# Transformer block with windowed attention, pooling branch and mixture of experts

A Trainium2 kernel in Tile, and a series of changes to it. Each change is traced through the code, then its result is given.

The kernel runs one transformer block for 512 tokens: modulated normalisation, attention over neighbouring blocks and 256 context rows, a pooling branch, a gated merge, and a 32-expert layer with top-4 routing. Most large matrix products split both operands into a rounded `F32R` high part and a low part, and `mm3` sums three of the four products in PSUM. Most large SBUF tiles live in the single-buffered tags of `sp` and are reused from phase to phase, `wk` holds rotating work tiles, and `cp` holds constants and small lasting tables. The attention loop interleaves the generators `att_a` and `att_b`, so one block's scores are traced alongside the previous block's value product. Data dependences between tiles, and the release of a slot before the next tile of its tag is written, order the engines.

## The inputs

The reference program's inputs, by name, type and shape:

~~~text
x: float32 [1, 512, 1024]
c: float32 [1, 1024]
ctx: float32 [1, 256, 1024]
c_ctx: float32 [1024]
w_ada: float32 [1, 1024, 6144]
b_ada: float32 [1, 6144]
norm1_g: float32 [1, 1024]
norm2_g: float32 [1, 1024]
w_in: float32 [1, 1024, 4608]
b_in: float32 [1, 4608]
attn_sink: float32 [1, 16]
w_pool: float32 [1, 4, 256, 256]
pool_scale: float32 [1, 1024]
w_attn_br: float32 [1, 1024, 1024]
w_pool_br: float32 [1, 1024, 1024]
w_out: float32 [1, 1024, 1024]
w_router: float32 [1, 1024, 32]
b_router: float32 [1, 32]
w_gu: float32 [1, 32, 1024, 2048]
b_gu: float32 [1, 32, 2048]
w_down: float32 [1, 32, 1024, 1024]
b_down: float32 [1, 32, 1024]
final_g: float32 [1024]
~~~

## The kernel

This version passes the check below.

~~~python
from contextlib import ExitStack
import numpy as np
import concourse.bass as bass
import concourse.tile as tile
from concourse import mybir
from concourse._compat import with_exitstack
F32 = mybir.dt.float32
F32R = mybir.dt.float32r
BF = mybir.dt.bfloat16
I32 = mybir.dt.int32
U32 = mybir.dt.uint32
AF = mybir.ActivationFunctionType
ALU = mybir.AluOpType
AX = mybir.AxisListType
P = 128
D = 1024
L = 512
LC = 256
KT = D // P
NT = L // P
NTC = LC // P
HD = 64
NKV = 4
GRP = 4
SCALE = HD ** -0.5
EPS = 1e-5
NE = 32
TOPK = 4
LIMIT = 7.0
ALPHA = 1.702
BIG = 4096.0
NEG = -1e30
POOL_W = (2, 4, 8, 16)
PAD = 8
OQ, OK, OV, OU, OGA, OGP = 0, 1024, 1280, 1536, 2560, 3584
R_C, R_CC, R_N1, R_PS, R_BIN, R_BADA, R_END = 0, 8, 16, 24, 32, 68, 84
def shape_constants():
    pos = np.arange(L)
    row = (pos // 64).astype(np.float32)
    col = (pos % 64).astype(np.float32)
    inv = np.float32(10000.0) ** (-np.arange(16, dtype=np.float32) / np.float32(16))
    inv = inv.astype(np.float32)
    cos = np.zeros((P, L), np.float32)
    sin = np.zeros((P, L), np.float32)
    for p in range(P):
        d = p % HD
        ang = ((row if d < 32 else col) * inv[d % 16]).astype(np.float32)
        cos[p] = np.cos(ang.astype(np.float64))
        sin[p] = np.sin(ang.astype(np.float64)) * (-1.0 if d % 32 < 16 else 1.0)
    cinv = np.zeros((4, L), np.float32)
    for g, w in enumerate(POOL_W):
        lo = np.clip(pos - w // 2, 0, L)
        hi = np.clip(pos + w // 2, 0, L)
        cinv[g] = np.float32(1.0) / (hi - lo).astype(np.float32)
    return np.concatenate([cos, sin], axis=1), cinv
@with_exitstack
def body(ctx, tc, x, c, cx, c_ctx, w_ada, b_ada, norm1_g, norm2_g, w_in, b_in, attn_sink, w_pool,
         pool_scale, w_attn_br, w_pool_br, w_out, w_router, b_router, w_gu, b_gu, w_down, b_down,
         final_g, rope_t, cinv_t, out, dbg=None):
    nc = tc.nc
    dbg = dbg or {}
    pe, dve, act, pool = nc.tensor, nc.vector, nc.scalar, nc.gpsimd
    x = x[0]
    cx = cx[0]
    w_ada, w_in, w_pool = w_ada[0], w_in[0], w_pool[0]
    w_attn_br, w_pool_br, w_out, w_router = w_attn_br[0], w_pool_br[0], w_out[0], w_router[0]
    w_gu, b_gu, w_down, b_down = w_gu[0], b_gu[0], w_down[0], b_down[0]
    out = out[0]
    cp = ctx.enter_context(tc.tile_pool(name="cp", bufs=1))
    sp = ctx.enter_context(tc.tile_pool(name="sp", bufs=1))
    wk = ctx.enter_context(tc.tile_pool(name="wk", bufs=1))
    ps = ctx.enter_context(tc.tile_pool(name="ps", bufs=1, space=bass.MemoryType.PSUM))
    dp = ctx.enter_context(tc.tile_pool(name="dp", bufs=1, space=bass.MemoryType.DRAM))
    def slot(i, shape, dt, name):
        return sp.tile(shape, dt, tag=f"s{i}", name=name)
    def wa(shape, dt, name):
        return wk.tile(shape, dt, tag="wa", bufs=2, name=name)
    def wb(shape, dt, name):
        return wk.tile(shape, dt, tag="wb", bufs=5, name=name)
    def small(shape, dt, name, bufs=4):
        return wk.tile(shape, dt, tag=f"sm_{name}", bufs=bufs, name=name)
    def ps_s(name):
        return ps.tile([P, 1024], F32, tag="S", bufs=2, name=name)
    def ps_b(tag, name):
        return ps.tile([P, 512], F32, tag=tag, bufs=2 if tag == "PT" else 1, name=name)
    rr = {"i": 0}
    def ps_any(name):
        rr["i"] += 1
        tag = ("PT", "PV", "PT", "PJ")[rr["i"] % 4]
        return ps_b(tag, name)
    def split(hi, lo, raw, eng="act"):
        if eng == "act":
            act.copy(hi, raw)
        elif eng == "pool":
            pool.tensor_copy(hi, raw)
        else:
            dve.tensor_copy(hi, raw)
        dve.tensor_sub(lo, raw, hi.bitcast(F32))
    def mm3(o, lh, ll, rh, rl, n, last=True, first=True):
        k = 0
        for i in range(n):
            for a, b in ((lh, rh), (ll, rh), (lh, rl)):
                pe.matmul(o, a(i), b(i), start=first and k == 0, stop=last and k == 3 * n - 1)
                k += 1
    jp = cp.tile([P, P], I32, name="jp")
    pool.iota(jp, pattern=[[1, P]], base=0, channel_multiplier=-1)
    ident = cp.tile([P, P], F32, name="ident")
    dve.tensor_scalar(ident, jp, 0.0, None, op0=ALU.is_equal)
    vec = wb([R_END, P], F32, "vec")
    for r, ap in ((R_C, c[0]), (R_CC, c_ctx), (R_N1, norm1_g[0]), (R_PS, pool_scale[0]),
                  (R_BIN, b_in[0]), (R_BADA, b_ada[0, 0:2048])):
        n = ap.shape[0] // P
        nc.sync.dma_start(vec[r:r + n, :], ap.rearrange("(r p) -> r p", p=P))
    xt = [slot((6, 7, 16)[i], [P, 2, D], F32, f"xt{i}") for i in range(3)]
    for i in range(3):
        src = x if i < 2 else cx
        r0 = i * 256 if i < 2 else 0
        nc.sync.dma_start(xt[i], src[r0:r0 + 256].rearrange("(t p) n -> p t n", p=P))
    pv = ps_b("PJ", "vecT")
    pe.transpose(pv[:, :R_END], vec, ident[:R_END, :R_END])
    col = cp.tile([P, R_END], F32, name="col")
    act.copy(col, pv[:, :R_END])
    sil = cp.tile([P, KT, 2], F32, name="sil")
    sg = cp.tile([P, 2 * KT], F32, name="sg")
    act.activation(sg, col[:, 0:16], AF.Sigmoid)
    dve.tensor_mul(sil.rearrange("p k s -> p s k"), sg.rearrange("p (s k) -> p s k", s=2),
                   col[:, 0:16].rearrange("p (s k) -> p s k", s=2))
    ss = cp.tile([P, 6], F32, name="ss")
    rs = cp.tile([P, 6], F32, name="rs")
    half = cp.tile([P, 6], F32, name="half")
    pool.memset(half, -0.5)
    def rsqrt(o, s, n, nm):
        v = small([P, 6], F32, "rv", 2)
        t = small([P, 6], F32, "rt", 2)
        dve.tensor_scalar(v[:, :n], s, 1.0 / D, EPS, op0=ALU.mult, op1=ALU.add)
        pool.tensor_tensor(o, v[:, :n], half[:, :n], op=ALU.pow)
        dve.tensor_mul(t[:, :n], o, o)
        dve.tensor_mul(t[:, :n], t[:, :n], v[:, :n])
        dve.tensor_scalar(t[:, :n], t[:, :n], -0.5, 1.5, op0=ALU.mult, op1=ALU.add)
        dve.tensor_mul(o, o, t[:, :n])
    for i in range(3):
        for j in range(2):
            jk = wa([P, D], F32, "junk")
            act.activation(jk, xt[i][:, j, :], AF.Square, accum_out=ss[:, 2 * i + j:2 * i + j + 1])
        rsqrt(rs[:, 2 * i:2 * i + 2], ss[:, 2 * i:2 * i + 2], 2, f"n1_{i}")
        for j in range(2):
            dve.tensor_scalar(xt[i][:, j, :], xt[i][:, j, :], rs[:, 2 * i + j:2 * i + j + 1], None,
                              op0=ALU.mult)
    hx = [[slot(2 * v + i, [P, 4, L], F32R, f"hx{v}{i}") for i in range(2)] for v in range(2)]
    hc = [slot(4 + v, [P, KT, LC], F32R, f"hc{v}") for v in range(2)]
    def hxa(v):
        return lambda k: hx[v][k // 4][:, k % 4, :]
    mod = cp.tile([P, 16, 2], F32, name="mod")
    sca = cp.tile([P, KT, 2], F32, name="sca")
    for j in range(4):
        for part in (1, 0):
            c0 = part * D + j * 256
            raw = slot((9, 10, 13, 14)[(2 * j + part) % 4], [P, KT, 256], F32, "wada")
            nc.sync.dma_start(raw, w_ada[:, c0:c0 + 256].rearrange("(k p) n -> p k n", p=P))
            pm = ps_any("ada")
            for k in range(KT):
                pe.matmul(pm[0:2, 0:256], sil[:, k, :], raw[:, k, :], start=k == 0, stop=k == KT - 1)
            mrow = wb([2, 256], F32, "mrow")
            act.copy(mrow, pm[0:2, 0:256])
            pm2 = ps_any("adaT")
            for m in range(2):
                pe.transpose(pm2[:, 2 * m:2 * m + 2], mrow[:, m * P:(m + 1) * P], ident[0:2, 0:2])
            r = part * KT + 2 * j
            dve.tensor_add(mod[:, r:r + 2, :], pm2[:, 0:4].rearrange("p (m s) -> p m s", s=2),
                           col[:, R_BADA + r:R_BADA + r + 2, None].to_broadcast([P, 2, 2]))
        k0 = 2 * j
        dve.scalar_tensor_tensor(sca[:, k0:k0 + 2, :], mod[:, KT + k0:KT + k0 + 2, :], 1.0,
                                 col[:, R_N1 + k0:R_N1 + k0 + 2, None].to_broadcast([P, 2, 2]),
                                 op0=ALU.add, op1=ALU.mult)
        for k in (k0, k0 + 1):
            pt = ps_s("hT")
            for i in range(6):
                pe.transpose(pt[:, i * P:(i + 1) * P], xt[i // 2][:, i % 2, k * P:(k + 1) * P], ident)
            th = wb([P, L], F32, "th")
            act.activation(th, pt[:, 0:L], AF.Identity, bias=mod[:, k, 0:1], scale=sca[:, k, 0:1])
            dve.tensor_copy(hxa(0)(k), th)
            dve.tensor_sub(hxa(1)(k), th, hxa(0)(k).bitcast(F32))
            tcx = wb([P, LC], F32, "tcx")
            act.activation(tcx, pt[:, L:L + LC], AF.Identity, bias=mod[:, k, 1:2],
                           scale=sca[:, k, 1:2])
            dve.tensor_copy(hc[0][:, k, :], tcx)
            dve.tensor_sub(hc[1][:, k, :], tcx, hc[0][:, k, :].bitcast(F32))
    if "hT" in dbg:
        for v in range(2):
            for i in range(2):
                nc.sync.dma_start(dbg["hT"][v, :, 4 * i:4 * i + 4, 0:L], hx[v][i].bitcast(F32))
            nc.sync.dma_start(dbg["hT"][v, :, :, L:], hc[v].bitcast(F32))
        return
    ring = {"r": 0}
    RD = (9, 10)
    def load_w(src, name):
        raw = slot(RD[ring["r"] % len(RD)], [P, KT, 256], F32, name)
        ring["r"] += 1
        nc.sync.dma_start(raw, src.rearrange("(k p) n -> p k n", p=P))
        return raw
    def hw(shape, dt, name):
        return wk.tile(shape, dt, tag="hw", bufs=4, name=name)
    def halves(raw, m, eng="act"):
        hi = hw([P, KT, P], F32R, "whi")
        lo = hw([P, KT, P], F32R, "wlo")
        split(hi, lo, raw[:, :, m * P:(m + 1) * P], eng)
        return (lambda k: hi[:, k, :]), (lambda k: lo[:, k, :])
    identb = cp.tile([P, P], BF, name="identb")
    pool.tensor_copy(identb, ident)
    mprev = cp.tile([P, P], BF, name="mprev")
    dve.tensor_scalar(mprev, jp, 0.0, NEG, op0=ALU.is_lt, op1=ALU.mult)
    mnext = cp.tile([P, P], BF, name="mnext")
    dve.tensor_scalar(mnext, jp, 0.0, NEG, op0=ALU.is_gt, op1=ALU.mult)
    onesf = cp.tile([P, P], F32, name="onesf")
    pool.memset(onesf, 1.0)
    ones1 = onesf[0:1, :]
    sink = cp.tile([P, 16], F32, name="sink")
    nc.sync.dma_start(sink, bass.AP(tensor=attn_sink.tensor, offset=attn_sink.offset, ap=[[0, P], [1, 16]]))
    nsink = cp.tile([P, 16], F32, name="nsink")
    dve.tensor_scalar(nsink, sink, -1.0, None, op0=ALU.mult)
    rope = slot("17a", [P, 2 * L], F32, "rope")
    vc = slot("17b", [P, NTC, NKV, P], F32R, "vc")
    nc.sync.dma_start(rope, rope_t)
    bv = cp.tile([1, 256], F32, name="bv")
    nc.sync.dma_start(bv, b_in[0:1, OV:OV + 256])
    swap = [(i + 16) % 32 for i in range(32)]
    def bcol(off, m):
        return col[:, R_BIN + off // P + m:R_BIN + off // P + m + 1]
    def roped(pt, off, m, nm):
        t = wb([P, L], F32, "rope_t")
        act.activation(t, pt, AF.Identity, bias=bcol(off, m), scale=1.0)
        t2 = wb([P, L], F32, "rope_s")
        dve.stream_shuffle(t2, t, swap)
        pool.tensor_mul(t, t, rope[:, 0:L])
        dve.tensor_mul(t2, t2, rope[:, L:])
        dve.tensor_add(t, t, t2)
        return t
    kkx = [slot(13 + v, [P, NKV, L], F32R, f"kkx{v}") for v in range(2)]
    kkc = slot(15, [P, 2, NKV, LC], F32R, "kkc")
    vx = slot(16, [P, NT, NKV, P], F32R, "vx")
    raw = load_w(w_in[:, OK:OK + 256], "wk_")
    for m in range(2):
        wh, wl = halves(raw, m)
        pt = ps_s("kps")
        mm3(pt[:, 0:L], wh, wl, hxa(0), hxa(1), KT)
        mm3(pt[:, L:L + LC], wh, wl,
            lambda k: hc[0][:, k, :], lambda k: hc[1][:, k, :], KT)
        kr = roped(pt[:, 0:L], OK, m, "k")
        kc = wb([P, LC], F32, "kc")
        act.activation(kc, pt[:, L:L + LC], AF.Identity, bias=bcol(OK, m), scale=1.0)
        for par in range(2):
            g = 2 * m + par
            r = slice(par * 64, par * 64 + 64)
            ro = slice(64 - par * 64, 128 - par * 64)
            for src, hi, lo in ((kr, kkx[0][:, g, :], kkx[1][:, g, :]),
                                (kc, kkc[:, 0, g, :], kkc[:, 1, g, :])):
                act.copy(hi[r], src[r])
                act.copy(hi[ro], src[r])
                dve.tensor_sub(lo[r], src[r], hi[r].bitcast(F32))
                dve.tensor_sub(lo[ro], src[r], hi[r].bitcast(F32))
    raw = load_w(w_in[:, OV:OV + 256], "wv_")
    wh, wl = slot(6, [P, KT, 256], F32R, "wvh"), slot(7, [P, KT, 256], F32R, "wvl")
    for i in range(2):
        k = slice(4 * i, 4 * i + 4)
        split(wh[:, k], wl[:, k], raw[:, k])
    for t in range(NT + NTC):
        if t < NT:
            lh, ll = [(lambda k, v=v: hxa(v)(k)[:, t * P:(t + 1) * P]) for v in range(2)]
            dst = vx[:, t]
        else:
            lh, ll = [(lambda k, v=v: hc[v][:, k, (t - NT) * P:(t - NT + 1) * P]) for v in range(2)]
            dst = vc[:, t - NT]
        pt = ps_any("vps")
        pe.matmul(pt[:, 0:256], ones1, bv, start=True, stop=False)
        mm3(pt[:, 0:256], lh, ll, lambda k: wh[:, k, :], lambda k: wl[:, k, :], KT, first=False)
        pv4 = pt[:, 0:256].rearrange("p (g d) -> p g d", g=NKV)
        act.copy(dst[:, :, 0:HD], pv4)
        dve.tensor_sub(dst[:, :, HD:P], pv4, dst[:, :, 0:HD].bitcast(F32))
    def q_proj(g):
        raw = load_w(w_in[:, OQ + g * 256:OQ + g * 256 + 256], "wq_")
        qs = slot(18 + g % 2, [P, GRP, L], F32R, "qs")
        for m in range(2):
            wh, wl = halves(raw, m)
            pt = ps_b("PJ", "qps")
            mm3(pt, wh, wl, hxa(0), hxa(1), KT)
            qr = roped(pt, OQ, 2 * g + m, "q")
            for par in range(2):
                hd = 2 * m + par
                r = slice(par * 64, par * 64 + 64)
                ro = slice(64 - par * 64, 128 - par * 64)
                act.copy(qs[r, hd, :], qr[r])
                dve.tensor_sub(qs[ro, hd, :], qr[r], qs[r, hd, :].bitcast(F32))
        return qs
    def att_a(g, n, qs):
        lo_b, hi_b = max(n - 1, 0), min(n + 1, NT - 1)
        nl = hi_b - lo_b + 1
        W = LC + nl * P
        prob = wk.tile([P, GRP, 640], F32, tag="wa", bufs=2, name="prob")
        den = small([P, GRP], F32, "den")
        nm = small([P, GRP], F32, "nm")
        es = small([P, GRP], F32, "es")
        for h in range(GRP):
            hd = GRP * g + h
            S = ps_s("S")
            qa = qs[:, h, n * P:(n + 1) * P]
            pe.matmul(S[:, 0:LC], qa, kkc[:, 0, g, :], start=True, stop=False)
            pe.matmul(S[:, 0:LC], qa, kkc[:, 1, g, :], start=False, stop=True)
            for a, b in ((0, min(2, nl)), (2, nl)):
                if a >= b:
                    continue
                o = S[:, LC + a * P:LC + b * P]
                ks = slice((lo_b + a) * P, (lo_b + b) * P)
                pe.matmul(o, qa, kkx[0][:, g, ks], start=True, stop=False)
                for blk in range(a, b):
                    if lo_b + blk != n:
                        pe.matmul(S[:, LC + blk * P:LC + (blk + 1) * P], identb,
                                  mprev if lo_b + blk < n else mnext, start=False, stop=False)
                pe.matmul(o, qa, kkx[1][:, g, ks], start=False, stop=True)
            nmh = nm[:, h:h + 1]
            dve.reduce_max(nmh, S[:, 0:W], axis=AX.X)
            dve.tensor_scalar(nmh, nmh, -SCALE, nsink[:, hd:hd + 1], op0=ALU.mult, op1=ALU.min)
            act.activation(prob[:, h, 0:W], S[:, 0:W], AF.Exp, bias=nmh, scale=SCALE,
                           accum_out=den[:, h:h + 1])
            act.activation(es[:, h:h + 1], sink[:, hd:hd + 1], AF.Exp, bias=nmh, scale=1.0)
            pool.tensor_add(den[:, h:h + 1], den[:, h:h + 1], es[:, h:h + 1])
            dve.reciprocal(den[:, h:h + 1], den[:, h:h + 1])
            pool.tensor_scalar(prob[:, h, 0:W], prob[:, h, 0:W], den[:, h:h + 1], None, op0=ALU.mult)
            yield
        yield prob
    def att_b(g, n, prob, at):
        lo_b, hi_b = max(n - 1, 0), min(n + 1, NT - 1)
        nk = NTC + hi_b - lo_b + 1
        o = ps_b("PV", "pv")
        for j in range(nk):
            tp = ps_b("PT", "tp")
            for h in range(GRP):
                pe.transpose(tp[:, h * P:(h + 1) * P], prob[:, h, j * P:(j + 1) * P], ident)
            ph = wk.tile([P, L], F32R, tag="ph", bufs=3, name="ph")
            pl = wk.tile([P, L], F32R, tag="pl", bufs=3, name="pl")
            split(ph, pl, tp)
            vv = vc[:, j, g, :] if j < NTC else vx[:, lo_b + j - NTC, g, :]
            pe.matmul(o, vv, ph, start=j == 0, stop=False)
            pe.matmul(o, vv, pl, start=False, stop=j == nk - 1)
            yield
        tv = wk.tile([64, L], F32, tag="tv", bufs=1, name="tv")
        act.copy(tv, o[64:128, :])
        ot = wk.tile([P, 2, P], F32, tag="ot", bufs=1, name="ot")
        o4 = o.rearrange("p (m e q) -> p e m q", e=2, q=P)
        t4 = tv.rearrange("p (m e q) -> p e m q", e=2, q=P)
        for par in range(2):
            dve.tensor_add(ot[par * 64:par * 64 + 64], o4[0:64, par], t4[:, par])
        split(at[:, 0, :, n * P:(n + 1) * P], at[:, 1, :, n * P:(n + 1) * P], ot)
        yield
    def zip_run(a, b):
        res = None
        live = [t for t in (a, b) if t is not None]
        while live:
            for t in list(live):
                try:
                    r = next(t)
                    if r is not None:
                        res = r
                except StopIteration:
                    live.remove(t)
        return res
    at = []
    qcur = q_proj(0)
    qnext = None
    prob = None
    prev = None
    for u in range(4 * NKV + 1):
        g, n = divmod(u, 4)
        if u < 4 * NKV:
            if n == 0:
                at.append(slot(4 + g, [P, 2, 2, L], F32R, f"at{g}"))
                if g:
                    qcur = qnext
            if n == 1 and g + 1 < NKV:
                qnext = q_proj(g + 1)
        nxt = zip_run(att_a(g, n, qcur) if u < 4 * NKV else None,
                      att_b(prev[0], prev[1], prob, at[prev[0]]) if prev else None)
        prob, prev = nxt, (g, n)
    qs = qcur
    if "kk" in dbg:
        for v in range(2):
            nc.sync.dma_start(dbg["kk"][v, :, :, 0:L], kkx[v].bitcast(F32))
            nc.sync.dma_start(dbg["kk"][v, :, :, L:], kkc[:, v].bitcast(F32))
            nc.sync.dma_start(dbg["vx"], vx.bitcast(F32))
            nc.sync.dma_start(dbg["vc"], vc.bitcast(F32))
            nc.sync.dma_start(dbg["qs"], qs.bitcast(F32))
    if "at" in dbg:
        for g in range(NKV):
            nc.sync.dma_start(dbg["at"][g], at[g].bitcast(F32))
        return
    def bc_row(ap1d, n):
        return bass.AP(tensor=ap1d.tensor, offset=ap1d.offset, ap=[[0, P], [1, n]])
    inv = [slot(("17a", "17b")[i], [P, 2, L], F32, "inv") for i in range(2)]
    for i in range(2):
        nc.sync.dma_start(inv[i].rearrange("p g l -> p (g l)"),
                          bass.AP(tensor=cinv_t.tensor, offset=cinv_t.offset + 2 * i * L, ap=[[0, P], [1, 2 * L]]))
    po = []
    for g, w in enumerate(POOL_W):
        raw = load_w(w_in[:, OU + g * 256:OU + (g + 1) * 256], "wu_")
        wpr = wk.tile([P, 2, 256], F32, tag="pl", bufs=3, name="wpr")
        nc.sync.dma_start(wpr, w_pool[g].rearrange("(k p) n -> p k n", p=P))
        wph = wk.tile([P, 2, 256], F32R, tag="ph", bufs=3, name="wph")
        wpl = wk.tile([P, 2, 256], F32R, tag="pl", bufs=3, name="wpl")
        split(wph, wpl, wpr)
        df = slot(18 + g % 2, [P, 2, 2, L], F32R, "diff")
        for m in range(2):
            wh, wl = halves(raw, m)
            pt = ps_any("ups")
            mm3(pt, wh, wl, hxa(0), hxa(1), KT)
            buf = wa([P, 3, L + 2 * PAD], F32, "ubuf")
            up = buf[:, 0]
            pool.memset(up[:, 0:PAD], 0.0)
            pool.memset(up[:, PAD + L:], 0.0)
            act.activation(up[:, PAD:PAD + L], pt, AF.Identity, bias=bcol(OU, 2 * g + m), scale=1.0)
            cur, d, i = up, 1, 0
            a0 = PAD - w // 2
            while d < w:
                d *= 2
                nxt = buf[:, 1 + i % 2]
                n = L + w - d
                pool.tensor_add(nxt[:, a0:a0 + n], cur[:, a0:a0 + n], cur[:, a0 + d // 2:a0 + d // 2 + n])
                cur = nxt
                i += 1
            mean = cur[:, a0:a0 + L]
            dve.tensor_mul(mean, mean, inv[g // 2][:, g % 2, :])
            dve.tensor_sub(mean, mean, up[:, PAD:PAD + L])
            split(df[:, 0, m, :], df[:, 1, m, :], mean)
        pg = slot(13 + g, [P, 2, 2, L], F32R, f"po{g}")
        po.append(pg)
        for m in range(2):
            ms = slice(m * P, (m + 1) * P)
            pt = ps_any("mixps")
            mm3(pt, lambda k: wph[:, k, ms], lambda k: wpl[:, k, ms],
                lambda k: df[:, 0, k, :], lambda k: df[:, 1, k, :], 2)
            sc = col[:, R_PS + 2 * g + m:R_PS + 2 * g + m + 1]
            act.activation(pg[:, 0, m, :], pt, AF.Copy, bias=0.0, scale=sc)
            dve.scalar_tensor_tensor(pg[:, 1, m, :], pt, sc, pg[:, 0, m, :].bitcast(F32),
                                     op0=ALU.mult, op1=ALU.subtract)
    def hsel(tiles, v):
        return lambda k: tiles[k // 2][:, v, k % 2, :]
    rowb = [wa([P, 2, D], F32, f"rowb{i}") for i in range(2)]
    g1b, s2b, t2b, g2b = rowb[0][:, 0], rowb[0][:, 1], rowb[1][:, 0], rowb[1][:, 1]
    def ada_row(dst, part, cc):
        c0 = part * D + cc * 256
        raw = load_w(w_ada[:, c0:c0 + 256], "wada2")
        o = dst[:, cc * 256:(cc + 1) * 256]
        nc.sync.dma_start(o, bc_row(b_ada[0, c0:c0 + 256], 256))
        ac = wb([P, 256], F32, "adaacc")
        dve.tensor_scalar(ac, raw[:, 0, :], sil[:, 0, 0:1], None, op0=ALU.mult)
        for k in range(1, KT):
            dve.scalar_tensor_tensor(ac, raw[:, k, :], sil[:, k, 0:1], ac, op0=ALU.mult, op1=ALU.add)
        pt = ps_any("adaps")
        pe.matmul(pt[:, 0:256], onesf, ac, start=True, stop=True)
        dve.tensor_add(o, o, pt[:, 0:256])
    rows = [(g1b, 2), (s2b, 4), (t2b, 3), (g2b, 5)]
    mg0 = [slot(("17a", "17b")[v], [P, 2, L], F32R, f"mg0{v}") for v in range(2)]
    mg = [slot(18 + i, [P, 2, 2, L], F32R, f"mg{i}") for i in range(2)]
    mgx = [[wk.tile([P, L], F32R, tag=("ph", "pl")[v], bufs=3, name="mgx") for m in range(2)]
           for v in range(2)]
    def mga(k, v):
        if k < 2:
            return mg0[v][:, k, :]
        return mg[k // 2 - 1][:, v, k % 2, :] if k < 6 else mgx[v][k - 6]
    for cc in range(4):
        cs = slice(cc * 256, (cc + 1) * 256)
        gated = []
        for off, wbr, src in ((OGA, w_attn_br, at), (OGP, w_pool_br, po)):
            raw = load_w(w_in[:, off + cc * 256:off + (cc + 1) * 256], "wg_")
            sgs = []
            for m in range(2):
                wh, wl = halves(raw, m)
                pt = ps_any("gps")
                mm3(pt, wh, wl, hxa(0), hxa(1), KT)
                sg_ = wb([P, L], F32, "sg")
                act.activation(sg_, pt, AF.Sigmoid, bias=bcol(off, 2 * cc + m), scale=1.0)
                sgs.append(sg_)
            raw = load_w(wbr[:, cs], "wbr_")
            for m in range(2):
                wh, wl = halves(raw, m)
                pt = ps_any("brps")
                mm3(pt, wh, wl, hsel(src, 0), hsel(src, 1), KT)
                dve.tensor_mul(sgs[m], pt, sgs[m])
            gated.append(sgs)
        for m in range(2):
            pool.tensor_add(gated[0][m], gated[0][m], gated[1][m])
            split(mga(2 * cc + m, 0), mga(2 * cc + m, 1), gated[0][m])
        for r in range(4):
            ada_row(*rows[cc], r)
    if "po" in dbg:
        for g in range(4):
            nc.sync.dma_start(dbg["po"][g], po[g].bitcast(F32))
        for k in range(8):
            for v in range(2):
                nc.sync.dma_start(dbg["mg"][v, :, k, :], mga(k, v).bitcast(F32))
        for i in range(2):
            nc.sync.dma_start(dbg["rowb"][i], rowb[i])
        return
    h2d = dp.tile([L, D], F32, name="h2d")
    x1d = dp.tile([L, D], F32, name="x1d")
    g2d = dp.tile([1, D], F32, name="g2d")
    acc = dp.tile([L + P, D], F32, name="acc")
    nc.scalar.dma_start(g2d, g2b[0:1, :])
    ws, wsh = [], []
    for i in range(4):
        raw = load_w(w_out[:, i * 256:(i + 1) * 256], "wo")
        hi = slot(i, [P, KT, 256], F32R, f"woh{i}")
        lo = slot(13 + i, [P, KT, 256], F32R, f"wol{i}")
        for j in range(2):
            k = slice(4 * j, 4 * j + 4)
            split(hi[:, k], lo[:, k], raw[:, k])
        ws.append(lo)
        wsh.append(hi)
    n2row = hw([P, D], F32, "n2row")
    wr = hw([P, KT, NE], F32, "wr")
    nc.sync.dma_start(wr, w_router.rearrange("(k p) e -> p k e", p=P))
    br = cp.tile([1, NE], F32, name="br")
    nc.sync.dma_start(br, b_router)
    bdn = hw([NE, D], F32, "bdn")
    nc.sync.dma_start(bdn, b_down)
    dve.tensor_scalar(s2b, s2b, 1.0, None, op0=ALU.add)
    nc.sync.dma_start(n2row, bc_row(norm2_g[0], D))
    dve.tensor_mul(s2b, s2b, n2row)
    iota32 = cp.tile([P, NE], F32, name="iota32")
    pool.iota(iota32, pattern=[[1, NE]], base=0, channel_multiplier=0, allow_small_or_imprecise_dtypes=True)
    iota128 = cp.tile([P, P], F32, name="iota128")
    pool.iota(iota128, pattern=[[1, P]], base=1, channel_multiplier=0, allow_small_or_imprecise_dtypes=True)
    slotc = cp.tile([P, 1], F32, name="slotc")
    pool.iota(slotc, pattern=[[0, 1]], base=L, channel_multiplier=1, allow_small_or_imprecise_dtypes=True)
    tokc = cp.tile([P, NT], F32, name="tokc")
    pool.iota(tokc, pattern=[[P, NT]], base=-int(BIG), channel_multiplier=1,
              allow_small_or_imprecise_dtypes=True)
    lstr = cp.tile([P, P], BF, name="lstr")
    dve.tensor_scalar(lstr, jp, 0.0, None, op0=ALU.is_gt)
    onesb = cp.tile([P, P], BF, name="onesb")
    pool.memset(onesb, 1.0)
    ct = cp.tile([P, NT, NE, 4], F32R, name="ct")
    ctf = ct.bitcast(F32)
    dve.tensor_copy(ct[:, :, :, 0], tokc[:, :, None].to_broadcast([P, NT, NE]))
    dve.tensor_scalar(ct[:, :, :, 3], tokc[:, :, None].to_broadcast([P, NT, NE]), 0.0, None, op0=ALU.mult)
    Mb = cp.tile([P, NT, NE], BF, name="Mb")
    G = cp.tile([P, NT, NE], F32, name="G")
    rank1 = cp.tile([P, NT, NE], F32, name="rank1")
    ss2 = cp.tile([P, NT], F32, name="ss2")
    rs2 = cp.tile([P, NT], F32, name="rs2")
    zrow = wb([P, 512], F32, "zrow")
    pool.memset(zrow, 0.0)
    for i in range(2):
        nc.gpsimd.dma_start(acc[L:L + P, i * 512:(i + 1) * 512], zrow)
    for t in range(NT):
        ts = slice(t * P, (t + 1) * P)
        xh = slot(4 + t % 2, [P, 2, D], F32, "xh")
        x1, h2 = xh[:, 0], xh[:, 1]
        nc.sync.dma_start(x1, x[ts])
        for i in range(4):
            cs = slice(i * 256, (i + 1) * 256)
            pt = ps_any("ops")
            mm3(pt[:, 0:256], lambda k: mga(k, 0)[:, ts], lambda k: mga(k, 1)[:, ts],
                lambda k: wsh[i][:, k, :], lambda k: ws[i][:, k, :], KT)
            dve.tensor_mul(h2[:, cs], pt[:, 0:256], g1b[:, cs])
            dve.tensor_add(x1[:, cs], x1[:, cs], h2[:, cs])
        nc.scalar.dma_start(x1d[ts], x1)
        act.activation(h2, x1, AF.Square, accum_out=ss2[:, t:t + 1])
        rsqrt(rs2[:, t:t + 1], ss2[:, t:t + 1], 1, f"n2_{t}")
        dve.scalar_tensor_tensor(h2, x1, rs2[:, t:t + 1], s2b, op0=ALU.mult, op1=ALU.mult)
        dve.tensor_add(h2, h2, t2b)
        nc.scalar.dma_start(h2d[ts], h2)
        ht = slot(6 + t % 2, [P, KT, P], F32, "h2T")
        for i in range(2):
            pt = ps_b("PT", "h2ps")
            for k in range(4):
                pe.transpose(pt[:, k * P:(k + 1) * P], h2[:, (4 * i + k) * P:(4 * i + k + 1) * P], ident)
            act.copy(ht[:, 4 * i:4 * i + 4, :].rearrange("p k t -> p (k t)"), pt)
        pl_ = ps_b("PJ", "lgps")
        pe.matmul(pl_[:, 0:NE], ones1, br, start=True, stop=False)
        for k in range(KT):
            pe.matmul(pl_[:, 0:NE], ht[:, k, :], wr[:, k, :], start=False, stop=k == KT - 1)
        lg = small([P, NE], F32, "lg", 2)
        act.copy(lg, pl_[:, 0:NE])
        if "lg" in dbg:
            nc.sync.dma_start(dbg["lg"][ts], lg)
        v8 = small([P, 8], F32, "v8", 2)
        i8 = small([P, 8], U32, "i8", 2)
        dve.max(v8, lg)
        dve.max_index(i8, v8, lg)
        ixf = small([P, TOPK], F32, "ixf", 2)
        dve.tensor_copy(ixf, i8[:, 0:TOPK])
        nv = small([P, 1], F32, "nv", 2)
        dve.tensor_scalar(nv, v8[:, 0:1], -1.0, None, op0=ALU.mult)
        ex = small([P, TOPK], F32, "ex", 2)
        sm = small([P, 1], F32, "sm", 2)
        act.activation(ex, v8[:, 0:TOPK], AF.Exp, bias=nv, scale=1.0, accum_out=sm)
        dve.reciprocal(sm, sm)
        dve.tensor_scalar(ex, ex, sm, None, op0=ALU.mult)
        oh4 = wb([P, TOPK, NE], F32, "oh4")
        dve.tensor_tensor(oh4, iota32[:, None, :].to_broadcast([P, TOPK, NE]),
                          ixf[:, :, None].to_broadcast([P, TOPK, NE]), op=ALU.is_equal)
        m32 = small([P, NE], F32, "m32", 2)
        dve.reduce_sum(m32, oh4.rearrange("p j e -> p e j"), axis=AX.X)
        dve.tensor_copy(Mb[:, t, :], m32)
        dve.tensor_mul(oh4, oh4, ex[:, :, None].to_broadcast([P, TOPK, NE]))
        dve.reduce_sum(G[:, t, :], oh4.rearrange("p j e -> p e j"), axis=AX.X)
        pr = ps_b("PV", "rkps")
        for tt in range(t):
            pe.matmul(pr[:, 0:NE], onesb, Mb[:, tt, :], start=tt == 0, stop=False)
        pe.matmul(pr[:, 0:NE], lstr, Mb[:, t, :], start=t == 0, stop=True)
        dve.scalar_tensor_tensor(rank1[:, t, :], pr[:, 0:NE], 1.0, m32, op0=ALU.add, op1=ALU.mult)
        dve.tensor_copy(ct[:, t, :, 1], G[:, t, :])
        dve.tensor_sub(ct[:, t, :, 2], G[:, t, :], ctf[:, t, :, 1])
    if "h2" in dbg:
        nc.sync.dma_start(dbg["h2"], h2d)
        nc.sync.dma_start(dbg["x1"], x1d)
        nc.sync.dma_start(dbg["G"], G)
        nc.sync.dma_start(dbg["rank1"], rank1)
        return
    RS, HS, LS = (9, 10, 18, 19, 13, 14, 15, 16), (0, 1, 2), (3, 4, 5)
    mr = {"r": 0, "h": 0, "x": 0}
    def mload(src):
        raw = slot(RS[mr["r"] % len(RS)], [P, 4, L], F32, "mw")
        mr["r"] += 1
        nc.sync.dma_start(raw, src)
        return raw
    def msplit(raw):
        hi = slot(HS[mr["h"] % len(HS)], [P, 4, L], F32R, "mwh")
        lo = slot(LS[mr["h"] % len(LS)], [P, 4, L], F32R, "mwl")
        mr["h"] += 1
        split(hi, lo, raw)
        return hi, lo
    bgr = wk.tile([2 * NE, 2 * D], F32, tag="wa", bufs=2, name="bgr")
    for i in range(2):
        nc.sync.dma_start(bgr[i * NE:(i + 1) * NE, :], b_gu)
    bgh = slot(6, [2 * NE, 2 * D], F32R, "bgh")
    act.copy(bgh, bgr)
    dve.tensor_sub(bgh[NE:2 * NE], bgr[NE:2 * NE], bgh[NE:2 * NE].bitcast(F32))
    selm = cp.tile([2 * NE, NE], F32R, name="selm")
    dve.tensor_add(selm, ident[0:2 * NE, 0:NE], ident[0:2 * NE, NE:2 * NE])
    xgb = [hw([P, D], F32, f"xgb{i}") for i in range(2)]
    for i in range(2):
        pool.memset(xgb[i], 0.0)
    def prep(e, dyn=None):
        oh = wk.tile([P, NT, P], F32R, tag="ph", bufs=3, name="oh")
        for t in range(NT):
            r = rank1[:, t, e:e + 1] if dyn is None else dyn[0][:, t:t + 1]
            pool.tensor_scalar(oh[:, t, :], iota128, r, None, op0=ALU.is_equal)
        sl = ps_b("PT", "slps")
        for t in range(NT):
            pe.matmul(sl[:, 0:4], oh[:, t, :], ct[:, t, e, :] if dyn is None else dyn[1][:, t, :],
                      start=t == 0, stop=t == NT - 1)
        ig = small([P, 1], I32, "ig")
        iscat = small([P, 1], I32, "iscat")
        gt = small([P, 1], F32, "gt")
        dve.tensor_scalar(ig, sl[:, 0:1], BIG, None, op0=ALU.add)
        dve.tensor_scalar(iscat, sl[:, 0:1], BIG, slotc, op0=ALU.add, op1=ALU.min)
        dve.reduce_sum(gt, sl[:, 1:3], axis=AX.X)
        xg = xgb[mr["x"] % 2]
        mr["x"] += 1
        pool.indirect_dma_start(out=xg, out_offset=None, in_=h2d,
                                in_offset=bass.IndirectOffsetOnAxis(ap=ig[:, :1], axis=0),
                                bounds_check=L - 1, oob_is_err=False)
        xT = wk.tile([P, 2, KT, P], F32R, tag="wa", bufs=2, name="xT")
        for i in range(2):
            pt = ps_b("PT", "xTps")
            for k in range(4):
                pe.transpose(pt[:, k * P:(k + 1) * P], xg[:, (4 * i + k) * P:(4 * i + k + 1) * P], ident)
            p3 = pt.rearrange("p (k s) -> p k s", k=4)
            split(xT[:, 0, 4 * i:4 * i + 4, :], xT[:, 1, 4 * i:4 * i + 4, :], p3)
        return xT, iscat, gt
    def up_gate(xT, bias_mm, wsrc):
        if mr["x"] % 2:
            a8 = slot(7, [P, 2, KT, P], F32R, "aT")
            aT = (a8[:, 0], a8[:, 1])
        else:
            aT = [slot(("17a", "17b")[v], [P, KT, P], F32R, f"aT{v}") for v in range(2)]
        for j in range(2):
            gu = ps_s("gu")
            for s in range(2):
                bias_mm(gu[:, s * L:(s + 1) * L], s * D + j * L)
            for kh in range(2):
                for s in range(2):
                    raw = mload(wsrc(kh, s * D + j * L))
                    wh, wl = msplit(raw)
                    o = gu[:, s * L:(s + 1) * L]
                    for k in range(4):
                        kk = 4 * kh + k
                        for a, b in ((0, wh), (1, wh), (0, wl)):
                            pe.matmul(o, xT[:, a, kk, :], b[:, k, :], start=False,
                                      stop=kk == KT - 1 and b is wl)
            gm = wb([P, L], F32, "gm")
            dve.tensor_scalar(gm, gu[:, 0:L], LIMIT, None, op0=ALU.min)
            sgm = wb([P, L], F32, "sgm")
            act.activation(sgm, gm, AF.Sigmoid, scale=ALPHA)
            ln = wb([P, L], F32, "ln")
            dve.tensor_scalar(ln, gu[:, L:2 * L], LIMIT, -LIMIT, op0=ALU.min, op1=ALU.max)
            dve.scalar_tensor_tensor(ln, ln, 1.0, gm, op0=ALU.add, op1=ALU.mult)
            av = wk.tile([P, L], F32, tag="tv", bufs=1, name="av")
            dve.tensor_mul(av, ln, sgm)
            pt = ps_b("PT", "aTps")
            for k in range(4):
                pe.transpose(pt[:, k * P:(k + 1) * P], av[:, k * P:(k + 1) * P], ident)
            p3 = pt.rearrange("p (k s) -> p k s", k=4)
            split(aT[0][:, 4 * j:4 * j + 4, :], aT[1][:, 4 * j:4 * j + 4, :], p3)
        return aT
    def down(aT, gt, iscat, wsrc):
        y = hw([P, D], F32, "y")
        for n in range(2):
            o = ps_b(("PV", "PJ")[n], "dn")
            for kh in range(2):
                wh, wl = msplit(mload(wsrc(kh, n * L)))
                for k in range(4):
                    kk = 4 * kh + k
                    for a, b in ((0, wh), (1, wh), (0, wl)):
                        pe.matmul(o, aT[a][:, kk, :], b[:, k, :], start=kk == 0 and a == 0 and b is wh,
                                  stop=kk == KT - 1 and b is wl)
            act.activation(y[:, n * L:(n + 1) * L], o, AF.Copy, scale=gt)
        pool.indirect_dma_start(out=acc, out_offset=bass.IndirectOffsetOnAxis(ap=iscat[:, :1], axis=0),
                                in_=y, in_offset=None, compute_op=ALU.add)
    gT = wk.tile([NE, L], F32, tag="pl", bufs=3, name="gT")
    pt = ps_b("PT", "gTps")
    for t in range(NT):
        pe.transpose(pt[0:NE, t * P:(t + 1) * P], G[:, t, :], ident)
    act.copy(gT, pt[0:NE, :])
    ab = slot(5, [P, 2, D], F32, "ab")
    ab2 = slot(7, [P, 2, D], F32, "ab2")
    for t in range(NT):
        a = (ab, ab2)[t // 2][:, t % 2, :]
        for i in range(2):
            pt = ps_any("abps")
            pe.matmul(pt, gT[:, t * P:(t + 1) * P], bdn[:, i * L:(i + 1) * L], start=True, stop=True)
            act.copy(a[:, i * L:(i + 1) * L], pt)
        nc.scalar.dma_start(acc[t * P:(t + 1) * P], a)
    def static_srcs(e):
        def bias_mm(o, c0):
            pe.matmul(o, selm[:, e:e + 1].to_broadcast([2 * NE, P]), bgh[:, c0:c0 + L], start=True,
                      stop=False)
        def gsrc(kh, c0):
            return w_gu[e, kh * 512:(kh + 1) * 512, c0:c0 + L].rearrange("(k p) n -> p k n", p=P)
        def dsrc(kh, c0):
            return w_down[e, kh * 512:(kh + 1) * 512, c0:c0 + L].rearrange("(k p) n -> p k n", p=P)
        return bias_mm, gsrc, dsrc
    nxt = prep(0)
    for e in range(NE):
        xT, iscat, gt = nxt
        bias_mm, gsrc, dsrc = static_srcs(e)
        aT = up_gate(xT, bias_mm, gsrc)
        if e + 1 < NE:
            nxt = prep(e + 1)
        down(aT, gt, iscat, dsrc)
    rb3 = wb([P, 3, NE, NT], F32, "rb3")
    for b in range(3):
        dve.tensor_scalar(rb3[:, b], rank1.rearrange("p t e -> p e t"), -float(P * (b + 1)), None,
                          op0=ALU.add)
    pt = ps_b("PJ", "cnt")
    for t in range(NT):
        pe.matmul(pt[:, 0:NE], onesb, Mb[:, t, :], start=t == 0, stop=t == NT - 1)
    mxc = small([P, 4], F32, "mxc", 1)
    dve.reduce_max(mxc[:, 0:1], pt[:, 0:NE], axis=AX.X)
    for b in range(3):
        dve.tensor_scalar(mxc[:, b + 1:b + 2], mxc[:, 0:1], P * (b + 1) + 0.5, float(NE), op0=ALU.is_gt,
                          op1=ALU.mult)
    trip = small([P, 2], F32, "trip", 1)
    dve.reduce_sum(trip[:, 0:1], mxc[:, 1:4], axis=AX.X)
    tripi = small([P, 1], I32, "tripi", 1)
    dve.tensor_copy(tripi, trip[:, 0:1])
    n_over = nc.values_load(tripi[0:1, 0:1], min_val=0, max_val=3 * NE)
    with tc.For_i(0, n_over, 1) as it:
        e = it % NE
        brow = slot(6, [1, 2 * D], F32, "brow")
        nc.sync.dma_start(brow, b_gu[bass.ds(e, 1), :])
        dr = wb([P, NT], F32, "dr")
        dve.tensor_copy(dr, rb3.rearrange("p b e t -> p (b e) t")[:, bass.ds(it, 1), :])
        dc = wb([P, NT, 4], F32R, "dc")
        dve.tensor_copy(dc, ctf[:, :, bass.ds(e, 1), :])
        def dbias(o, c0):
            pe.matmul(o, ones1, brow[:, c0:c0 + L], start=True, stop=False)
        def dgsrc(kh, c0):
            return w_gu[bass.ds(e, 1), kh * 512:(kh + 1) * 512, c0:c0 + L].rearrange(
                "o (k p) n -> p (o k) n", p=P)
        def ddsrc(kh, c0):
            return w_down[bass.ds(e, 1), kh * 512:(kh + 1) * 512, c0:c0 + L].rearrange(
                "o (k p) n -> p (o k) n", p=P)
        xT, iscat, gt = prep(None, dyn=(dr, dc))
        aT = up_gate(xT, dbias, dgsrc)
        down(aT, gt, iscat, ddsrc)
    gfr = slot(18, [P, 2, D], F32, "gfr")
    g2r, fgr = gfr[:, 0], gfr[:, 1]
    nc.sync.dma_start(g2r, bc_row(g2d[0], D))
    nc.sync.dma_start(fgr, bc_row(final_g, D))
    ss3 = cp.tile([P, NT], F32, name="ss3")
    rs3 = cp.tile([P, NT], F32, name="rs3")
    for t in range(NT):
        ts = slice(t * P, (t + 1) * P)
        fx = slot((0, 1, 2, 3)[t], [P, 2, D], F32, "fx")
        nc.sync.dma_start(fx[:, 0], x1d[ts])
        nc.sync.dma_start(fx[:, 1], acc[ts])
        dve.tensor_mul(fx[:, 1], fx[:, 1], g2r)
        dve.tensor_add(fx[:, 0], fx[:, 0], fx[:, 1])
        act.activation(fx[:, 1], fx[:, 0], AF.Square, accum_out=ss3[:, t:t + 1])
        rsqrt(rs3[:, t:t + 1], ss3[:, t:t + 1], 1, "fin")
        dve.scalar_tensor_tensor(fx[:, 0], fx[:, 0], rs3[:, t:t + 1], fgr, op0=ALU.mult, op1=ALU.mult)
        nc.sync.dma_start(out[ts], fx[:, 0])
_INS = ['x', 'c', 'ctx', 'c_ctx', 'w_ada', 'b_ada', 'norm1_g', 'norm2_g', 'w_in', 'b_in', 'attn_sink',
        'w_pool', 'pool_scale', 'w_attn_br', 'w_pool_br', 'w_out', 'w_router', 'b_router', 'w_gu', 'b_gu',
        'w_down', 'b_down', 'final_g']
_OUTS = [((1, L, D), 'float32')]
def kernel(**inputs):
    import concourse.bacc as bacc
    from concourse.bass_utils import run_bass_kernel_spmd
    nc = bacc.Bacc("TRN2", target_bir_lowering=False, num_devices=1)
    arrays, args = {}, []
    named = [(n, np.ascontiguousarray(inputs[n])) for n in _INS]
    named += list(zip(('rope', 'cinv'), shape_constants()))
    for name, a in named:
        arrays[f"in_{name}_dram"] = a
        args.append(nc.dram_tensor(f"in_{name}_dram", a.shape, mybir.dt.from_np(a.dtype),
                                   kind="ExternalInput").ap())
    for i, (shape, dtype) in enumerate(_OUTS):
        dt = mybir.dt.from_np(np.dtype(dtype))
        args.append(nc.dram_tensor(f"out_{i}_dram", shape, dt, kind="ExternalOutput").ap())
    with tile.TileContext(nc) as tc:
        body(tc, *args)
    r = run_bass_kernel_spmd(nc, [arrays], core_ids=[0])
    return r.results[0]["out_0_dram"]
~~~

## The check

Each version is built for the chip and then run in the instruction-level simulator with its race detector on. The run must end, and the outputs must be finite and agree with the reference within bounds. A version can fail by a data race (a PSUM bank conflict among them), a semaphore race, a deadlock, NaN or inf, wrong values, a read of memory that it has not written, or a refusal by the build. The simulator fills memory that was never written with NaN and refuses most reads of bytes that still belong to an earlier tile. Tile gives a tile its slot at its first write; tiles of one tag take their slots in the order in which the code first writes them, while other ready work may be reordered; a deadlock over slots is found when the kernel is built.

## Change 1, to the kernel above

~~~diff
--- before.py
+++ after.py
@@ -616,7 +616,7 @@
         nc.sync.dma_start(dbg["G"], G)
         nc.sync.dma_start(dbg["rank1"], rank1)
         return
-    RS, HS, LS = (9, 10, 18, 19, 13, 14, 15, 16), (0, 1, 2), (3, 4, 5)
+    RS, HS, LS = (9, 10, 17, 18, 13, 14, 15, 16), (0, 1, 2), (3, 4, 5)
     mr = {"r": 0, "h": 0, "x": 0}
     def mload(src):
         raw = slot(RS[mr["r"] % len(RS)], [P, 4, L], F32, "mw")
~~~

The change replaces the tags 18 and 19 in the third and fourth places of `RS`, the ring that `mload` walks, with 17 and 18. Two things are to be checked: whether every tag of `sp`, with `s17` beside `s17a`, `s17b` and `s19`, fits in a partition of SBUF together with the other pools, and whether each `RS` slot's earlier tile has had its last read before `mload` writes there.

No other `slot` call names 17: `rope`, `vc`, `inv`, `mg0` and `aT` take `s17a` and `s17b`, and `qs`, `diff` and `mg[1]` still take `s19`. So `s17` is a new tag, sized by `mw`, `[P, 4, L]` in F32, 8 KiB per partition. `sp` then has 17 tags of 8 KiB and two of 4 KiB, 144 KiB.

In `wk`, `wa` takes 2 × 10 KiB (`prob`), `wb` 5 × 2, `hw` 4 × 4, `ph` and `pl` 3 × 2 each, `tv` 2 and `ot` 1: 61 KiB before the `small` tags. `cp` needs over 6 KiB, with `ct` 2, `bv` 1 and six half-KiB tiles. The total passes 211 KiB, while the Trainium skill's SBUF page gives about 208 usable. `wk` is opened after `cp` and `sp`, so it finds too little room.

`s17` has no earlier tile. `mg[0]` in `s18` and the `wol` tiles are last read by `mm3` at `t = 3`, the `wo` tiles by `split`, all before the first `mload`. That order holds; the space does not.

Verdict: the build refuses it.

Result: the version was refused by the build.

~~~text
ValueError: Not enough space for pool "wk" with 62.84375 kb per partition, max_allocated=0 in MemoryType.SB. There was 54.90625 kb per partition left
  Pool allocated at kernel.py:71
  line 823, in kernel: body(tc, *args)
~~~

## Change 2, to the kernel above

~~~diff
--- before.py
+++ after.py
@@ -218,8 +218,8 @@
     nc.sync.dma_start(sink, bass.AP(tensor=attn_sink.tensor, offset=attn_sink.offset, ap=[[0, P], [1, 16]]))
     nsink = cp.tile([P, 16], F32, name="nsink")
     dve.tensor_scalar(nsink, sink, -1.0, None, op0=ALU.mult)
-    rope = slot("17a", [P, 2 * L], F32, "rope")
-    vc = slot("17b", [P, NTC, NKV, P], F32R, "vc")
+    rope = slot(17, [P, 2 * L], F32, "rope")
+    vc = wk.tile([P, NTC, NKV, P], F32R, tag="vc", bufs=1, name="vc")
     nc.sync.dma_start(rope, rope_t)
     bv = cp.tile([1, 256], F32, name="bv")
     nc.sync.dma_start(bv, b_in[0:1, OV:OV + 256])
~~~

The change gives `rope` the tag `s17` and moves `vc` to a tag of its own in `wk`, while `inv`, `mg0` and `aT` keep `s17a` and `s17b`. Two things are to be checked: whether `vc` keeps its contents until the last `att_b` has read them, and whether the tags of `sp` and `wk` together still fit in a partition of SBUF.

The tag `vc` of `wk` has `bufs=1` and one tile. The value projection fills it through `dst = vc[:, t - NT]` for `t` 4 and 5, and `att_b` reads `vc[:, j, g, :]` for `j` 0 and 1 until `u = 16`. No second tile of that tag is ever created, so nothing can take its bytes before the last `att_b`.

`rope` is `[P, 2 * L]` in F32, 4 KiB, and its tag `s17` is new. `inv`, `mg0` and `aT` still use `s17a` and `s17b`, so those two keep 4 KiB each. `sp` goes from 136 to 140 KiB: 16 tags of 8 KiB and three of 4.

`vc` is `[P, NTC, NKV, P]`, 1024 words or 4 KiB. It joins `wa` at 20 KiB, `wb` 10, `hw` 16, `ph` and `pl` 12, `tv` 2 and `ot` 1, so `wk` needs 65 KiB before the `small` tags. `cp` holds over 6 KiB. That is more than 211 KiB against the 208 a partition offers, 224 less 16 of DMA scratch. `wk`, opened after the other two, cannot be placed.

Verdict: the build refuses it.

Result: the version was refused by the build.

~~~text
ValueError: Not enough space for pool "wk" with 66.84375 kb per partition, max_allocated=0 in MemoryType.SB. There was 58.90625 kb per partition left
  Pool allocated at kernel.py:71
  line 823, in kernel: body(tc, *args)
~~~

## Change 3, to the kernel above

~~~diff
--- before.py
+++ after.py
@@ -507,8 +507,8 @@
     ws, wsh = [], []
     for i in range(4):
         raw = load_w(w_out[:, i * 256:(i + 1) * 256], "wo")
-        hi = slot(i, [P, KT, 256], F32R, f"woh{i}")
-        lo = slot(13 + i, [P, KT, 256], F32R, f"wol{i}")
+        hi = slot((2, 4, 6, 0)[i], [P, KT, 256], F32R, f"woh{i}")
+        lo = slot((3, 5, 7, 1)[i], [P, KT, 256], F32R, f"wol{i}")
         for j in range(2):
             k = slice(4 * j, 4 * j + 4)
             split(hi[:, k], lo[:, k], raw[:, k])
@@ -552,7 +552,7 @@
         nc.gpsimd.dma_start(acc[L:L + P, i * 512:(i + 1) * 512], zrow)
     for t in range(NT):
         ts = slice(t * P, (t + 1) * P)
-        xh = slot(4 + t % 2, [P, 2, D], F32, "xh")
+        xh = slot(13 + t % 2, [P, 2, D], F32, "xh")
         x1, h2 = xh[:, 0], xh[:, 1]
         nc.sync.dma_start(x1, x[ts])
         for i in range(4):
~~~

The change stores the split `w_out` tiles in slots 0 to 7 instead of 0 to 3 and 13 to 16, and moves `xh` to slots 13 and 14. Two things are to be checked: whether the last reads of `hx` and `at` precede the writes of `hi` and `lo`, and whether the tiles that hold slots 6 and 7 can be released before `ht` is first written there in each iteration.

`hx` is last read by the gate products and `at` by `hsel(src, 0)` and `hsel(src, 1)`, all at `cc` 3 or earlier. Those reads stand before the `w_out` loop and need none of its tiles, so slots 0 to 7 come free for `hi` and `lo`.

`woh2` now holds `s6`. Every `t` reads it as `wsh[2]`, the last time at `t = 3`, `i = 2`. But `ht = slot(6 + t % 2, ...)` is first written at `t = 0`, also in `s6`, and `sp` has `bufs=1`. So `ht` of `t = 0` waits for a product of `t = 3`.

That product waits for `ht`. `ps_any` has been called 86 times before the loop, so each `t` takes `PJ`, `PT`, `PV`, `PT`. `lgps` of `t = 0` holds `PJ` until its matmuls read `ht`; both `PT` buffers hold `h2ps`, waiting to be copied into `ht`; the next `PV` tile in order is `rkps`, which needs `Mb`, hence `lg`, hence `ht`. No `w_out` product of `t = 1` can start, `woh2` is never released, and the circle closes. `wol2` in `s7` repeats it for `t = 1`.

Verdict: it deadlocks.

Result: the version deadlocked.

~~~text
DeadlockException: Deadlock detected!
Tile bgr_5494 (needed by I-5495, InstDMACopy from kernel.py::634) is waiting for a slot of tag 'wa' of pool 'wk' (bufs=2); all of that tag's slots are held by rowb0_3443, rowb1_3444.
Tile mw_5617 (needed by I-5618, InstDMACopy from kernel.py::624) is waiting for a slot of tag 's18' of pool 'sp' (bufs=1); all of that tag's slots are held by mg0_3447.
Tile mw_5635 (needed by I-5636, InstDMACopy from kernel.py::624) is waiting for a slot of tag 's19' of pool 'sp' (bufs=1); all of that tag's slots are held by mg1_3448.
Tile xh_5318 (needed by I-5319, InstDMACopy from kernel.py::557) is waiting for a slot of tag 's14' of pool 'sp' (bufs=1); all of that tag's slots are held by xh_4969.
[cut]
~~~
